# A change to a kernel

A Trainium2 kernel in raw Bass. Each change is traced through the code before it is run; then its result is given, and at the end why.

## The inputs

From the reference program:

~~~python
D_MODEL = 1024
BATCH = 1
SEQ = 1024
DEPTH = 1
DEC_BATCH = 8
DEC_SEQ = 1
PAST_LEN = 2048
PAGE_SIZE = 128
HEAD_DIM = 64
NSA_HEADS = 8
NSA_GROUPS = 2
HPG = NSA_HEADS // NSA_GROUPS
ROT_DIM = HEAD_DIM // 4
ROPE_THETA = 500000.0
CMP_BLK = 32
CMP_STRIDE = 16
CMP_HID = HEAD_DIM
SLC_BLK = 64
N_SEL = 16
WINDOW = 512
Q_BLK = 128
HG_HEADS = 4
HG_FDIM = 128
HG_IDIM = 128
HG_CHUNK = 64
D_FF = 2816
CONV_W = 3
EPS = 1e-6
NEG = -1e30
NSA_WIDTH = NSA_HEADS * HEAD_DIM
KV_WIDTH = NSA_GROUPS * HEAD_DIM
HG_FWIDTH = HG_HEADS * HG_FDIM
HG_IWIDTH = HG_HEADS * HG_IDIM
IN_SPLITS = (NSA_WIDTH, KV_WIDTH, KV_WIDTH, KV_WIDTH, KV_WIDTH, KV_WIDTH, KV_WIDTH, 3 * NSA_HEADS,
             HG_FWIDTH, HG_FWIDTH, HG_IWIDTH, HG_IWIDTH, D_MODEL, D_MODEL)
N_IN = sum(IN_SPLITS)
kernel_name = 'nsa_hgrn2_gated_hybrid_step'
~~~

The reference program's inputs, by name, type and shape:

~~~text
x_prompt: float32 [1, 1024, 1024]
x_sample: float32 [8, 1, 1024]
cache_cmp_k: float32 [1, 160, 128, 2, 64]
cache_cmp_v: float32 [1, 160, 128, 2, 64]
cache_slc_k: float32 [1, 160, 128, 2, 64]
cache_slc_v: float32 [1, 160, 128, 2, 64]
cache_win_k: float32 [1, 8, 512, 2, 64]
cache_win_v: float32 [1, 8, 512, 2, 64]
state_hgrn: float32 [1, 8, 4, 128, 128]
state_ffn_conv: float32 [1, 8, 2, 2816]
page_table: int32 [8, 16]
c_prompt: float32 [1, 1024]
c_sample: float32 [8, 1024]
ada_w: float32 [1, 1024, 6144]
ada_b: float32 [1, 6144]
norm_attn: float32 [1, 1024]
norm_ffn: float32 [1, 1024]
w_in: float32 [1, 1024, 5400]
q_gain: float32 [1, 64]
k_gain: float32 [1, 3, 64]
cmp_w1: float32 [1, 2, 2048, 64]
cmp_w2: float32 [1, 2, 64, 64]
cmp_pe: float32 [1, 2, 32, 64]
hg_lb: float32 [2, 512]
hg_norm: float32 [1, 128]
w_br_nsa: float32 [1, 512, 1024]
w_br_hg: float32 [1, 512, 1024]
w_out: float32 [1, 1024, 1024]
w_up: float32 [1, 1024, 5632]
conv_w: float32 [1, 3, 2816]
conv_b: float32 [1, 2816]
w_down: float32 [1, 2816, 1024]
~~~

## The kernel

This version passes the check below. Parts that the changes do not touch are left out, as marked.

~~~python
import math
import numpy as np
import concourse.bass as bass
import concourse.mybir as mybir
F32 = mybir.dt.float32
F32R = mybir.dt.float32r
BF16 = mybir.dt.bfloat16
I32 = mybir.dt.int32
U32 = mybir.dt.uint32
U8 = mybir.dt.uint8
ALU = mybir.AluOpType
ACT = mybir.ActivationFunctionType
AX = mybir.AxisListType
P = 128
D = 1024
KT = D // P
SEQ = 1024
NB = 8
TOK = SEQ + NB
TT = SEQ // P
CH = TOK // 3
HD = 64
NH = 8
NG = 2
# ... lines 25 to 37 left out
WIN = 512
HGH = 4
DFF = 2816
FT = DFF // P
# ... lines 42 to 52 left out
        self.kind, self.t, self.h, self.lo, self.n, self.last = kind, t, h, lo, n, last
def rows_of(t):
    return P if t < TT else NB
class Chain:
    def __init__(self, sem):
        self.sem, self.base, self.n, self.per = sem, 0, 0, None
    def link(self, eng, ins):
        self.n += 1
        ins.then_inc(self.sem, 1)
        eng.wait_ge(self.sem, self.base + self.n)
    def enter(self, i, per):
        self.before = self.base + self.n
# ... lines 65 to 71 left out
    add = np.zeros((P, 2, P), np.float32)
# ... lines 73 to 107 left out
def allocate(nc):
# ... lines 109 to 112 left out
        whole, parts = sb(name, [P, size], F32), {}
# ... lines 114 to 121 left out
    s.xT, s.xT_r = view(x, 0, KT, TOK), x_short(0, KT, TOK)
    s.h_raw, h_short = region("hT", KT * TOK)
    s.hT = h_short(0, KT, TOK)
    s.ring, s.ring_short = region("ring", 8192)
    s.work, s.work_short = region("work", 25904)
    s.ident = sb("ident", [P, P], F32)
    s.identb = sb("identb", [P, P], BF16)
    s.ones = sb("ones", [P, P], F32)
    s.add = sb("add", [P, 2, P], BF16)
# ... lines 131 to 142 left out
    s.psall = nc.alloc_psum_tensor("psall", [P, 8 * 512], F32)
    s.ps = [s.psall[:, 512 * i:512 * (i + 1)] for i in range(8)]
    s.stage_sems = []
    def sem(name):
        s.stage_sems.append(nc.alloc_semaphore(name))
        return s.stage_sems[-1]
    s.sem = sem
    s.dve_chain = Chain(nc.alloc_semaphore("dve_chain"))
# ... lines 151 to 163 left out
def wait(eng, sem, value):
    if not isinstance(value, int) or value > 0:
        eng.wait_ge(sem, value)
# ... lines 167 to 170 left out
def view(t, start, *shape):
    n = 1
    for x in shape:
        n *= x
    v = t[:, start:start + n]
    if len(shape) == 1:
        return v
    names = "abcdef"[:len(shape)]
    return v.rearrange(f"p ({' '.join(names)}) -> p {' '.join(names)}", **dict(zip(names, shape)))
def bc(ap, shape):
    return ap.to_broadcast(list(shape))
def high(eng, hi, src):
    return eng.tensor_copy(hi, src)
def low(eng, lo, src, hi):
    return eng.tensor_tensor(lo, src, hi, ALU.subtract)
def product(pe, out, w, x, first, last):
    pe.matmul(out, w[0], x[0], start=first, stop=False)
    pe.matmul(out, w[0], x[1], start=False, stop=False)
    return pe.matmul(out, w[1], x[0], start=False, stop=last)
def first_programs(s, T, norm, projections, modulation):
    x_tm = view(s.work, 0, TT + 1, D)
    rows = view(s.work, 9216, P)
# ... lines 193 to 248 left out
        s.act_chain.link(act, act.activation(logs, sums, ACT.Ln, bias=s.eps[:, 0:1], scale=1.0 / D))
# ... lines 250 to 292 left out
        ch = s.dve_chain
# ... lines 294 to 335 left out
    ch = s.dve_chain
# ... lines 337 to 343 left out
        self.hi, self.lo = ([short[g % 2](at, KT, w) for g, (_, w) in enumerate(self.groups)] for at in (0, 4096))
# ... lines 345 to 374 left out
        self.v_copied, self.v_high, self.v_low = (s.sem(f"v_{n}") for n in ("copied", "high", "low"))
# ... lines 376 to 405 left out
        self.s, self.T = s, T
        self.rows = [view(s.work, 2048 * a, CMP_STRIDE, P) for a in range(2)]
# ... lines 408 to 427 left out
        ch = self.s.dve_chain
# ... lines 429 to 432 left out
def stage_token_major(nc, s, T, first, weights, norm, modulation, splits, inputs):
# ... lines 434 to 441 left out
    NT = TT + 1
# ... lines 443 to 446 left out
    normed, turned, turn_read = s.sem("t_normed"), s.sem("t_turned"), s.sem("t_turn_read")
    copied = s.sem("t_copied")
    sent = [s.sem(f"t_sent{i}") for i in range(3)]
    sent_v = s.sem("t_sent_v")
    with nc.Block() as block:
        @block.gpsimd
        def _(pool):
            first.gpsimd(pool)
            weights.take_low(pool, 1)
            for g in (2, 3):
                pool.wait_ge(mm, (g - 1) * NT)
                weights.load(pool, g)
                weights.take_low(pool, g)
            pool.wait_ge(mm, 3 * NT)
            pool.wait_ge(turn_read, 3 * NT)
            splits.round_keys(pool, 1)
            pool.wait_ge(splits.k_round, 2)
            for part in range(2):
                splits.low_values(pool, part)
        @block.sync
        def _(sp):
# ... lines 468 to 470 left out
            for u in range(NT, 3 * NT):
# ... lines 472 to 478 left out
                if g == 1:
                    for j, (pr, sa) in enumerate(((T["p_ck"], T["s_ck"]), (T["p_cv"], T["s_cv"]), (T["p_sk"], T["s_sk"]))):
                        dst = flat(pr[0, 0, rows]) if t < TT else flat(sa[0, :, 0])
                        sp.dma_start(dst, st[0:n, j * P:(j + 1) * P]).then_inc(sent[u % 3], 16)
                else:
                    dst = flat(T["p_sv"][0, 0, rows]) if t < TT else flat(T["s_sv"][0, :, 0])
                    sp.dma_start(dst, s.vkv[0:n, t, 0, :]).then_inc(sent_v, 16)
                    if t >= TT - WIN // P:
                        rows = slice((t - TT + WIN // P) * P, (t - TT + WIN // P + 1) * P)
                        dst = flat(T["p_wk"][0, 0, rows]) if t < TT else flat(T["s_wk"][0, :, WIN - 1])
                        sp.dma_start(dst, st[0:n, 0:P]).then_inc(sent[u % 3], 16)
                        dst = flat(T["p_wv"][0, 0, rows]) if t < TT else flat(T["s_wv"][0, :, WIN - 1])
# ... lines 491 to 560 left out
        def _(act):
            ch = s.act_chain
            def evacuate(u):
# ... lines 564 to 570 left out
                else:
                    dst = s.ksT if g == 1 else s.kwT
# ... lines 573 to 626 left out
        def _(v):
# ... lines 628 to 639 left out
            for u in range(3 * NT):
# ... lines 641 to 662 left out
                dst = parts(out) if g else out[0:n, :].rearrange("p (h k d) -> p k h d", k=NG, d=HD)
                if u >= 3:
                    v.wait_ge(turned, u - 2)
                if g >= 1 and u >= NT + 3:
                    done = sum((3 if w < 2 * NT else w % NT >= TT - WIN // P)
# ... lines 668 to 691 left out
def stage_compress(nc, s, T, splits, inputs):
    R = 4096
    rows, w1, pe_rows, prompt_in = inputs.rows, inputs.w1, inputs.pe_rows, inputs.prompt_in
# ... lines 695 to 703 left out
    turned, mixed, made = s.sem("c_turned"), s.sem("c_mixed"), s.sem("c_made")
# ... lines 705 to 729 left out
    with nc.Block() as block:
        @block.sync
        def _(sp):
            for i in range(3):
                sp.dma_start(w2[0:HD, i, :], T["cmp_w2"][0, i // 2]).then_inc(w2_in, 16)
        @block.gpsimd
        def _(pool):
            splits.round_keys(pool, 0)
            pool.wait_ge(splits.k_round, 4)
            pool.wait_ge(inputs.idx_ready, 1)
            for b in range(NB):
                for a, src in enumerate((T["cache_cmp_k"], T["cache_cmp_v"])):
                    pool.wait_ge(turned, 4 * (2 * b + a) + 4)
                    pool.indirect_dma_start(
                        out=rows[a].rearrange("p t c -> p (t c)"), out_offset=None,
                        in_=src[0].rearrange("n (j t) g d -> (n j) (t g d)", t=CMP_STRIDE),
                        in_offset=bass.IndirectOffsetOnAxis(ap=s.gidx[:, b:b + 1], axis=0)).then_inc(rows_in[a], 16)
# ... lines 747 to 802 left out
        def _(act):
            act.wait_ge(pe_terms, 1)
            def lift_gelu(q, a, n):
                m = n - 1
                act.wait_ge(mixed, 2 * q + a + 1)
                wait(act, summed, 2 * q + a - 1)
                src = view(s.ps[4 + a], 0, NG, P)
                act.activation(lifted[a][0:HD, :, 0:m], src[HD:P, :, 1:n], ACT.Identity,
                               bias=pe_h[0:HD, a:a + 1]).then_inc(lift, 1)
                act.wait_ge(summed, 2 * q + a + 1)
                wait(act, made, 2 * q + a - 1)
                act.activation(act_h[a][0:HD, :, 0:m], hid[a][0:HD, :, 0:m], ACT.Gelu_apprx_tanh).then_inc(gelu, 1)
            act.wait_ge(pe_read, 2)
            splits.place_keys(act, 0, 1)
            pipeline(act, evacuate(act, lambda o, i: act.activation(o, i, ACT.Copy), evac_a, (1, 3)), lift_gelu, nothing)
        @block.vector
        def _(v):
            ch = s.dve_chain
            v.wait_ge(pe_terms, 1)
            v.tensor_copy(view(s.ring, R, 32), s.ps[6][:, 0:32]).then_inc(pe_read, 1)
            v.wait_ge(pe_terms, 2)
            v.tensor_copy(pe_h[0:HD, :], s.ps[7][0:HD, 0:2]).then_inc(pe_read, 1)
            splits.lower_keys(v, 0, 1)
            def add(q, a, n):
                m = n - 1
                v.wait_ge(lift, 2 * q + a + 1)
                wait(v, gelu, 2 * q + a - 1)
                src = view(s.ps[4 + a], 0, NG, P)
                v.tensor_tensor(hid[a][0:HD, :, 0:m], src[0:HD, :, 0:m], lifted[a][0:HD, :, 0:m],
                                ALU.add).then_inc(summed, 1)
            def place(q, a, n):
                m = n - 1
                v.wait_ge(made, 2 * q + a + 1)
                if a == 0:
                    keys = s.kcT.rearrange("p q n -> p (q n)")
                    for g in range(NG):
                        half = slice(g * HD, (g + 1) * HD)
                        last = v.tensor_copy(keys[half, bass.ds(q * P, m)], s.ps[6][half, g * P:g * P + m])
                else:
                    values = s.vc.rearrange("p q n -> p (q n)")
                    last = v.tensor_copy(values[0:m, bass.ds(q * P, P)], s.ps[7][0:m, 0:P])
                last.then_inc(placed, 1)
            pipeline(v, evacuate(v, v.tensor_copy, evac_v, (0, 2)), add, place)
def stage_prompt_attention(nc, s, T, splits):
# ... lines 847 to 853 left out
    HALF = TT // 2
# ... lines 855 to 870 left out
    turned, high_done, low_done, pv = s.sem("a_turned"), s.sem("a_high"), s.sem("a_low"), s.sem("a_pv")
    o_half, o_done, o_moved = s.sem("a_o_half"), s.sem("a_o_done"), [s.sem(f"a_o_moved_{e}") for e in "pav"]
    units, tiles, items = [], [], []
# ... lines 874 to 914 left out
    def of_items(name, after, before=None, picked=("cmp", "head")):
# ... lines 916 to 937 left out
    with nc.Block() as block:
        @block.sync
        def _(sp):
            sp.dma_start(cmp_add_f, T["c_cmp_add"]).then_inc(masks_in, 16)
            sp.dma_start(cmp_mul, T["c_cmp_mul"]).then_inc(masks_in, 16)
        @block.gpsimd
        def _(pool):
            def queries(p):
                g, cols, buf = p % 2, token_cols(p), q_split[p % 2]
                half = slice(g * HD, (g + 1) * HD)
# ... lines 948 to 1069 left out
        def _(act):
            def queries(p):
                g, cols, buf = p % 2, token_cols(p), q_split[p % 2]
                half, other = slice(g * HD, (g + 1) * HD), slice((1 - g) * HD, (2 - g) * HD)
# ... lines 1074 to 1118 left out
        def _(v):
            ch = s.dve_chain
            def queries(p):
                g, cols, buf = p % 2, token_cols(p), q_split[p % 2]
                half, other = slice(g * HD, (g + 1) * HD), slice((1 - g) * HD, (2 - g) * HD)
# ... lines 1124 to 1192 left out
def stage_decode_attention(nc, s, T, next_weights):
# ... lines 1194 to 1204 left out
    rows = view(s.work, X3, 2048)[0:ROWS]
# ... lines 1206 to 1228 left out
    turned, hi_done, lo_done, scored = (s.sem(f"d_{n}") for n in ("turned", "hi", "lo", "scored"))
# ... lines 1230 to 1240 left out
    with nc.Block() as block:
        @block.sync
        def _(sp):
            for b in range(NB):
                sp.dma_start(win_keys[b], T["cache_win_k"][0, b].rearrange("(p t) g d -> p t (g d)", t=4)).then_inc(wk_in[b // 4], 16)
            sp.dma_start(gate, T["gate_rows"].rearrange("b (h c) -> (b h) c", c=3)).then_inc(small, 16)
            sp.dma_start(own, T["c_own"]).then_inc(small, 16)
            sp.dma_start(over[0:NC_S], T["c_over"]).then_inc(small, 16)
            sp.dma_start(lower, T["c_lower"]).then_inc(small, 16)
            sp.wait_ge(q_ready, 1)
            sp.wait_ge(turned, NB + 16)
            for b in range(LATE):
                sp.dma_start(win_vals[b], T["cache_win_v"][0, b].rearrange("(p t) g d -> p t (g d)", t=4)).then_inc(wv_in, 16)
            sp.wait_ge(selected, 1)
            for b in range(LATE, NB):
                sp.dma_start(win_vals[b], T["cache_win_v"][0, b].rearrange("(p t) g d -> p t (g d)", t=4)).then_inc(wv_in, 16)
            sp.wait_ge(scored, STEPS)
            next_weights.load(sp)
        @block.gpsimd
        def _(pool):
            def gather(src, b):
                pool.indirect_dma_start(
                    out=buf[of[b]].rearrange("p t c -> p (t c)"), out_offset=None,
                    in_=src[0].rearrange("n (j t) g d -> (n j) (t g d)", t=CMP_STRIDE),
                    in_offset=bass.IndirectOffsetOnAxis(ap=s.gidx[:, b:b + 1], axis=0)).then_inc(buf_in[of[b]], 16)
            for b in range(NB):
                if b >= 2:
                    pool.wait_ge(turned, 4 * (b - 1))
                gather(T["cache_slc_k"], b)
            for b in range(NB):
                if b < BUFS:
                    pool.wait_ge(turned, NB + 4 * (b + BUFS + 1))
                else:
                    pool.wait_ge(vals_used, b - BUFS + 1)
                gather(T["cache_slc_v"], b)
# ... lines 1276 to 1372 left out
        def _(act):
            ch = s.act_chain
            exps = [0]
            def exp_rows(weights, bias, total, new):
                exps[0] += 1
                act.wait_ge(v_to_a, exps[0])
                ch.link(act, act.activation(weights, weights, ACT.Exp, bias=bias, accum_out=total))
                if new is not None:
                    ch.link(act, act.activation(new, new, ACT.Exp, bias=bias))
                act.nop().then_inc(a_to_v, 1)
            for i in range(STEPS):
                act.wait_ge(turned, i + 1)
                wait(act, scored, i - SLOTS + 1)
                act.activation(keys_hi[i % SLOTS], s.ps[6 + i % 2], ACT.Copy).then_inc(hi_done, 1)
                if i == 3:
                    exp_rows(cmp_rows[:, 0:NC_S], st[:, 1:2], st[:, 2:3], None)
                if i == 14:
                    exp_rows(rows[:, 0:512], st[:, 5:6], st[:, 6:7], st[:, 4:5])
            exp_rows(rows[:, 0:2048], st[:, 5:6], st[:, 6:7], st[:, 3:4])
        @block.vector
        def _(v):
# ... lines 1394 to 1479 left out
            for g in range(NG):
                half = slice(g * HD, (g + 1) * HD)
# ... lines 1482 to 1512 left out
            for g in range(NG):
                half = slice(g * HD, (g + 1) * HD)
# ... lines 1515 to 1520 left out
        self.hi, self.lo = s.work_short(8256, KT, P), s.work_short(9288, KT, P)
# ... lines 1522 to 1531 left out
def stage_hgrn(nc, s, T, first_weights, next_weights):
# ... lines 1533 to 1537 left out
    X = [view(s.work, 21360, SEQ), view(s.work, 22384, SEQ), view(s.ring, 4096, SEQ)]
    state = view(s.ring, 5120, NB, P)
    vb = view(s.ring, 6144, NB, P)
    S = view(s.ring, 7168, TT, P)
    AT = view(s.work, 23408, TT, P)
# ... lines 1543 to 1548 left out
    dec, dec_d, ssq, rstd, lnv = (st[:, 24 + 8 * i:32 + 8 * i] for i in range(5))
# ... lines 1550 to 1562 left out
    rstd_d_ready, rstd_ready, dec_done = s.sem("g_rstd_d"), s.sem("g_rstd"), s.sem("g_dec_done")
    o_ready, o_scaled, o_turned, o_read = (s.sem(f"g_{n}") for n in ("o", "o_scaled", "o_turned", "o_read"))
# ... lines 1565 to 1577 left out
    with nc.Block() as block:
        @block.sync
        def _(sp):
            sp.dma_start(masks_f.bitcast(I32), T["c_levels"]).then_inc(masks_in, 16)
            for h in range(HGH):
                for i, c in enumerate(kinds):
                    j = 3 * h + i
                    if j == 0:
                        continue
                    if j >= 3:
                        sp.wait_ge(projected, 3 * (j - 1))
                    sp.dma_start(raw[j % 2], w_in[:, :, c + h * P:c + (h + 1) * P]).then_inc(w_loaded[j % 2], 16)
            sp.wait_ge(projected, SLOTS * HGH)
            next_weights.load(sp, 0)
        @block.gpsimd
        def _(pool):
# ... lines 1594 to 1601 left out
            def centre(h, u):
                bp = b[h % 2][:, 0:SEQ]
                pool.wait_ge(scanned, h + 1)
                if u in (0, 1, 2):
                    wait(pool, level, OUTS * (h - 1) + 5 + u)
                    dst = X[u]
                elif u == 3:
                    pool.wait_ge(level, OUTS * h + 2)
                    dst = X[1]
                elif u == 4:
                    pool.wait_ge(kd_turned, h + 1)
                    dst = X[0]
                elif u == 5:
                    pool.wait_ge(level, OUTS * h + 4)
                    dst = X[1]
# ... lines 1617 to 1669 left out
        def _(pe):
# ... lines 1671 to 1742 left out
            def turn_output(h):
                pe.wait_ge(o_scaled, h + 1)
                for c in range(TT):
                    last = pe.transpose(s.ps[6 + c // 4][:, (c % 4) * P:(c % 4 + 1) * P], o_tm[:, c, :], s.ident[:, :])
                last.then_inc(o_turned, 1)
# ... lines 1748 to 1757 left out
        def _(act):
# ... lines 1759 to 1768 left out
            def evacuate(n):
# ... lines 1770 to 1789 left out
                if c == 2 and kind != 1:
                    act.wait_ge(evac, n + 1)
                    x, done = (b[p], sig_f) if kind == 0 else (k[1 - p], sig_g)
# ... lines 1793 to 1842 left out
        def _(v):
# ... lines 1844 to 1881 left out
            def pick(h, u):
# ... lines 1883 to 1886 left out
                dst = AT.rearrange("p c (b h m) -> p c b h m", h=2, m=m)[:, :, :, 1, :]
# ... lines 1888 to 1898 left out
            def weigh(h, u):
# ... lines 1900 to 1902 left out
                if u == 6:
                    half = x[:, 0:SEQ // 2]
# ... lines 1905 to 1979 left out
        self.hi, self.lo = ([s.ring_short(4096 * i + at, 2, KT, P) for i in range(2)] for at in (0, 2048))
# ... lines 1981 to 1995 left out
        self.hi, self.lo = ([s.ring_short(2048 * i + at, 2, 4, P) for i in range(2)] for at in (0, 1024))
# ... lines 1997 to 2001 left out
        raw, cols = self.raw[n % 2], slice(n * P, (n + 1) * P)
        for dst, src in ((raw[0:HD, 0], self.nsa[0, :, :, cols]), (raw[HD:P, 0], self.nsa[1, :, :, cols]),
                         (raw[:, 1], self.hg[:, :, cols])):
# ... lines 2005 to 2017 left out
        self.hi, self.lo = ([s.ring_short(4096 + 2048 * i + at, KT, P) for i in range(2)] + [x[:, :, cols] for x in (h_short, t_short)]
                            for at, cols in ((0, HI), (1024, LO)))
# ... lines 2020 to 2031 left out
class SecondNorm:
    def __init__(self, s):
        self.s = s
        self.cols = (slice(0, 2 * CH), slice(2 * CH, SEQ))
        self.t, self.lo = view(s.work, 0, KT, TOK), s.work_short(0, KT, TOK)
# ... lines 2037 to 2072 left out
        s, cols = self.s, self.cols[p]
# ... lines 2074 to 2076 left out
        s, cols = self.s, self.cols[p]
# ... lines 2078 to 2081 left out
        s, cols = self.s, self.cols[p]
# ... lines 2083 to 2085 left out
    def decode_columns(self, v):
        s, ch, t, part = self.s, self.s.dve_chain, self.t, self.part
        dec = slice(SEQ, TOK)
# ... lines 2089 to 2093 left out
def mix_programs(s, T, gates, branches, outs, ups, norm):
# ... lines 2095 to 2111 left out
    made, added = s.sem("w_made"), s.sem("w_added")
# ... lines 2113 to 2121 left out
    def done(j):
        return 2 * (j + 1) if j < KT else KT + j + 1
    def sync(sp):
        def load_panel(q):
            dst, i, _ = home(q)
# ... lines 2127 to 2147 left out
        for n in range(KT):
            if n < 4:
                sp.dma_start(s.xT[:, 2 * n:2 * n + 2, :], T["x_spill"][:, 2 * n:2 * n + 2, :]).then_inc(x_in[n], 16)
# ... lines 2151 to 2167 left out
        for j in range(4, 2 * KT):
            sp.wait_ge(made, done(j - 4))
# ... lines 2170 to 2185 left out
    def tensor(pe):
# ... lines 2187 to 2230 left out
        for j in range(2 * KT):
# ... lines 2232 to 2243 left out
            for c in ((0, 1) if j < KT else (2,)) if j else ():
# ... lines 2245 to 2248 left out
                wait(pe, added, i - BANKS + 1)
# ... lines 2250 to 2263 left out
    def scalar(act):
        for n in range(KT):
            for b in range(2):
                for c in range(3):
                    if (n, b, c) == (KT - 1, 1, 2):
                        act.wait_ge(gated, GATES)
                        for k in range(4):
                            act.activation(o_hi[:, k, :], o[:, k, :], ACT.Copy).then_inc(o_cut, 1)
# ... lines 2272 to 2274 left out
            if n == KT - 1:
                for k in range(4, KT):
                    act.activation(o_hi[:, k, :], o[:, k, :], ACT.Copy).then_inc(o_cut, 1)
# ... lines 2278 to 2280 left out
        for n in range(KT):
            act.wait_ge(mixed, n + 1)
            act.activation(mix_hi[:, n, :], gate[0][:, n, :], ACT.Copy).then_inc(mix_cut, 1)
# ... lines 2284 to 2290 left out
        for n in range(KT):
            act.wait_ge(added, 2 * n + 2)
# ... lines 2293 to 2295 left out
        for n in range(KT):
            act.wait_ge(added, 2 * KT + n + 1)
# ... lines 2298 to 2306 left out
    def vector(v):
        ch = s.dve_chain
# ... lines 2309 to 2311 left out
        for k in range(KT):
            v.wait_ge(o_cut, k + 1)
            low(v, o_lo[:, k, :], o[:, k, :], o_hi[:, k, :]).then_inc(o_split, 1)
# ... lines 2315 to 2321 left out
        def lower(n):
            v.wait_ge(mix_cut, n + 1)
            low(v, mix_lo[:, n, :], gate[0][:, n, :], mix_hi[:, n, :]).then_inc(mix_split, 1)
        for n in range(KT):
# ... lines 2326 to 2328 left out
            if n == KT - 1:
                v.wait_ge(panel_used, PANELS)
                finish_modulation(s, v, LATE, 6 * KT, s.ps[6])
                v.nop().then_inc(mod_read, 1)
# ... lines 2333 to 2337 left out
        def add(i, n, c):
# ... lines 2339 to 2344 left out
            if c < 2:
                last.then_inc(added, 1)
            else:
                at = s.xT[:, n, SEQ:TOK]
                ch.link(v, v.tensor_tensor(part[:, n, :], ps[:, m:CH], s.mod[:, G1 + n, 1:NB + 1], ALU.mult))
                v.tensor_tensor(at, at, part[:, n, :], ALU.add).then_inc(added, 1)
        for n in range(KT):
# ... lines 2352 to 2358 left out
            if n == 3:
                v.wait_ge(rows_turned, 1)
                v.tensor_copy(s.bufT.rearrange("p (f j b) -> p f j b", j=2, b=NB),
                              view(s.ps[4], 0, FT, NB, 2).rearrange("p f b j -> p f j b")).then_inc(rows_copied, 1)
# ... lines 2363 to 2383 left out
    mix.added, mix.banks_free, mix.rows_copied = added, MADE, rows_copied
    return mix
class UpWeights:
    def __init__(self, s, T):
        self.raw = [view(s.ring, 4096 * f + 2048, 2, KT, P) for f in range(2)]
        self.parts = [[s.ring_short(4096 * f + 2048 * i, 2, KT, P) for i in range(2)] for f in range(2)]
        rows = view(s.work, 0, KT, TOK)
        self.rows = [rows[0:2 * NB, f // 5, f % 5 * P:(f % 5 + 1) * P] for f in range(FT)]
# ... lines 2392 to 2396 left out
    def load(self, sp, f, h):
        for part in range(2):
            sp.dma_start(self.raw[h][:, part], self.w_up[:, :, bass.ds(part * DFF + f * P, P)]).then_inc(self.loaded[h], 16)
    def load_rows(self, sp):
        state = self.state[0].rearrange("b j f -> (b j) f")
        sp.dma_start(self.row_parts[0], state[:, 0:20 * P].rearrange("r (k w) -> r k w", k=4)).then_inc(self.rows_in, 16)
        sp.dma_start(self.row_parts[1], state[:, 20 * P:DFF]).then_inc(self.rows_in, 16)
    def take_high(self, v, f):
        v.wait_ge(self.loaded[f], 32)
        high(v, self.parts[f][0], self.raw[f]).then_inc(self.cut, 1)
    def take_low(self, pool, f):
        pool.wait_ge(self.cut, f + 1)
        low(pool, self.parts[f][1], self.raw[f], self.parts[f][0]).then_inc(self.split, 1)
def stage_ffn(nc, s, T, mix, up_weights, norm):
    GR = FT // 2
    w_dn = T["w_down"].rearrange("(g e p) n -> p (g e) n", e=2, p=P)
    hi, lo = s.hT, s.work_short(0, KT, TOK)
    a = [view(s.work, 12384 + 2064 * i, 2, TOK) for i in range(2)]
    aH, aL = ([s.work_short(at + 2064 * i, 2, TOK) for i in range(2)] for at in (8256, 12384))
    u = view(s.work, 16512, SEQ + 2)
    y = view(s.work, 17540, TOK)
    tails = view(s.work, 18572, FT * (NB + 2))
    bufT = s.bufT
    dec = view(s.work, 19144, KT, NB)
    rows = view(s.work, 19208, DFF)
    raw_d = view(s.work, 19208 + 2048, 2, D)
    wd = [s.work_short(19208 + 2048 * i, 2, D) for i in range(2)]
    raw_last, wd_last = view(s.ring, 2048, 2, D), [s.ring_short(2048 * i, 2, D) for i in range(2)]
    raw_u, wu, up_in, load_up = up_weights.raw, up_weights.parts, up_weights.loaded, up_weights.load
    dn_in, dn_cut = s.sem("f_dn_in"), s.sem("f_dn_cut")
    up_cut, up_split = up_weights.cut, up_weights.split
    last_in = s.sem("f_last_in")
    dn_split, a_ready = s.sem("f_dn_split"), s.sem("f_a_ready")
    u_made, v_made, d_made, added = s.sem("f_u_made"), s.sem("f_v_made"), s.sem("f_d_made"), s.sem("f_added")
    buf_out, turned, copied, out = s.sem("f_buf_out"), s.sem("f_turned"), s.sem("f_copied"), s.sem("f_out")
# ... lines 2432 to 2437 stand in the diff
            if ch:
                ch.enter(i, per)
            body(2 * i + 1, 1, True, True)
            body(2 * i + 2, 0, True, True)
        if ch:
            ch.leave(GR // 2)
        body(GR, 1, False, True)
    with nc.Block() as block:
        @block.sync
        def _(sp):
            def load_down(g):
                sp.wait_ge(d_made, 24 * g + 1)
                sp.dma_start(raw_d, w_dn[:, bass.ds(2 * g, 2), :]).then_inc(dn_in, 16)
            mix.sync(sp)
            with sp.Fori(0, GR - 1) as g:
                for h in range(2):
                    f = 2 * g + 2 + h
                    sp.wait_ge(v_made, 3 * (f - 1))
                    load_up(sp, f, h)
# ... lines 2457 to 2466 stand in the diff
            pool.dma_start(T["s_cf"][0, :, 0], T["state_ffn_conv"][0, :, 1]).then_inc(buf_out, 16)
            def low_up(f, h):
                pool.wait_ge(up_cut, f + 1)
                low(pool, wu[h][1], raw_u[h], wu[h][0]).then_inc(up_split, 1)
            def body(g, par, up, down):
                if up and down:
                    low_up(2 * g + 1, 1)
                if down:
                    pool.wait_ge(dn_cut, g)
                    low(pool, wd[1], raw_d, wd[0]).then_inc(dn_split, 1)
                if up:
                    if up != "last":
                        low_up(2 * g + 2, 0)
                    else:
                        pool.wait_ge(dn_cut, GR)
                        low(pool, wd_last[1], raw_last, wd_last[0]).then_inc(dn_split, 1)
            body(0, 0, True, False)
            with pool.Fori(0, GR // 2 - 1) as i:
                body(2 * i + 1, 1, True, True)
                body(2 * i + 2, 0, True, True)
            body(GR - 2, 1, True, True)
            body(GR - 1, 0, "last", True)
            pool.wait_ge(buf_out, 16)
        @block.tensor
        def _(pe):
            mix.tensor(pe)
            pe.sem_inc(d_made, 1)
            def body(g, par, up, down):
                for h in range(2 if up else 0):
                    f = 2 * g + h
                    pe.wait_ge(up_split, f + 1)
                    if f == 0:
                        def first(part, c, k):
                            cols = slice(c * CH, (c + 1) * CH)
                            last = product(pe, s.ps[3 * part + c][:, 0:CH], [w[:, part, k, :] for w in wu[0]],
                                           (hi[:, k, cols], lo[:, k, cols]), k == 0, k == KT - 1)
                            if k == KT - 1:
                                last.then_inc((u_made, v_made)[part], 1)
                        for part, c, free in ((0, 0, 21), (0, 1, 22), (1, 0, 24), (1, 1, 24)):
                            pe.wait_ge(mix.added, free)
# ... lines 2507 to 2518 left out
                    for part, (read, made) in enumerate(((u_read, u_made), (v_read, v_made))):
                        pe.wait_ge(read, 3 * f + 1)
                        for c in range(3):
                            cols = slice(c * CH, (c + 1) * CH)
                            for k in range(KT):
                                last = product(pe, s.ps[3 * part + c][:, 0:CH], [w[:, part, k, :] for w in wu[h]],
# ... lines 2525 to 2531 stand in the diff
                        for c in range(3):
# ... lines 2533 to 2553 stand in the diff
            mix.scalar(act)
            act.sem_inc(u_read, 1)
            act.wait_ge(mix.rows_copied, 1)
            def body(g, par, up, down):
                for h in range(2 if up else 0):
                    f = 2 * g + h
                    act.wait_ge(conv_v, f + 1)
                    for c in range(3):
                        m = CH if c < 2 else CH - NB
                        act.wait_ge(u_made, 3 * f + c + 1)
                        last = act.activation(u[:, 2 + c * CH:2 + c * CH + m], s.ps[c][:, 0:m], ACT.Copy)
                        if c < 2:
                            last.then_inc(u_read, 1)
                    ch.link(act, last)
                    act.activation(tails[:, bass.ds(10 * f, 2)], s.ps[2][:, m - 2:m], ACT.Copy)
                    ch.link(act, act.activation(tails[:, bass.ds(10 * f + 2, NB)], s.ps[2][:, m:CH], ACT.Copy))
                    act.nop().then_inc(u_read, 1)
                    tap, bias = conv[:, bass.ds(2 * FT + f, 1)], conv[:, bass.ds(3 * FT + f, 1)]
                    act.wait_ge(v_read, 3 * f + 1)
                    act.activation(y[:, 0:SEQ], u[:, 2:SEQ + 2], ACT.Identity, scale=tap, bias=bias)
                    act.activation(y[:, SEQ:TOK], tails[:, bass.ds(10 * f + 2, NB)], ACT.Identity, scale=tap,
                                   bias=bias).then_inc(conv_a, 1)
# ... lines 2576 to 2581 stand in the diff
            mix.vector(v)
            ch.link(v, v.memset(u[:, 0:2], 0.0))
            v.memset(dec, 0.0)
            def cut_up(f, h, times):
                v.wait_ge(up_in[h], 32 * times)
                v.wait_ge(v_made, 3 * (f - 1))
                high(v, wu[h][0], raw_u[h]).then_inc(up_cut, 1)
            v.sem_inc(v_read, 1)
            v.sem_inc(conv_v, 1)
            v.sem_inc(added, 2)
            def convolve(f):
                v.wait_ge(conv_a, f + 1)
                taps = [conv[:, bass.ds(j * FT + f, 1)] for j in range(2)]
                ch.link(v, v.scalar_tensor_tensor(out=y[:, 0:SEQ], in0=u[:, 1:SEQ + 1], scalar=taps[1],
                                                  in1=y[:, 0:SEQ], op0=ALU.mult, op1=ALU.add))
                v.scalar_tensor_tensor(out=y[:, 0:SEQ], in0=u[:, 0:SEQ], scalar=taps[0], in1=y[:, 0:SEQ],
                                       op0=ALU.mult, op1=ALU.add)
                yd = y[:, SEQ:TOK]
                ch.link(v, v.scalar_tensor_tensor(out=yd, in0=bufT[:, bass.ds(16 * f + NB, NB)], scalar=taps[1],
# ... lines 2601 to 2619 stand in the diff
                if down and up:
                    v.wait_ge(dn_in, 16 * g)
                    v.wait_ge(d_made, 24 * (g - 1) + 1)
                    high(v, wd[0], raw_d).then_inc(dn_cut, 1)
                if up:
                    convolve(2 * g)
                    hidden(2 * g, 0, par)
                    if more:
                        cut_up(2 * g + 2, 0, g + 2)
                    else:
                        v.wait_ge(last_in, 16)
                        v.wait_ge(v_made, 3 * (FT - 1))
                        high(v, wd_last[0], raw_last).then_inc(dn_cut, 1)
                    convolve(2 * g + 1)
                if down:
                    for n in range(KT):
                        for c in range(3):
                            m = CH if c < 2 else CH - NB
                            ps = s.ps[6 + (3 * n + c) % 2]
                            v.wait_ge(d_made, 24 * (g - 1) + 3 * n + c + 2)
                            if c == 2:
                                ch.link(v, v.tensor_tensor(dec[:, n, :], dec[:, n, :], ps[:, m:CH], ALU.add))
# ... lines 2642 to 2648 stand in the diff
                ch.enter(i, 2 * (8 + KT))
                body(2 * i + 1, 1, True, True)
                body(2 * i + 2, 0, True, True)
            ch.leave(GR // 2 - 1)
            body(GR - 2, 1, True, True)
            body(GR - 1, 0, True, True, more=False)
# ... lines 2655 to 2702 stand in the diff
        self.x = view(s.work, 12384, KT, TOK)
        self.scaled, self.hi_ready, self.dec_ready = (s.sem(f"n1_{n}") for n in ("scaled", "hi", "dec"))
        self.ready = s.sem("n1_ready")
        self.spilled = [s.sem(f"n1_spilled{i}") for i in range(KT // 2)]
    def spill(self, sp, T):
        for i in range(KT // 2):
            sp.dma_start(T["x_spill"][:, 2 * i:2 * i + 2, :], self.s.xT[:, 2 * i:2 * i + 2, :]).then_inc(self.spilled[i], 16)
# ... lines 2710 to 2712 left out
    def take_high(self, act, k):
        act.wait_ge(self.scaled, k + 1)
        act.activation(self.s.hT[:, k, 0:SEQ], self.x[:, k, 0:SEQ], ACT.Copy).then_inc(self.hi_ready, 1)
# ... lines 2716 to 2720 left out
    def decode_columns(self, v):
        s, ch, dec = self.s, self.s.dve_chain, slice(SEQ, TOK)
        x = self.x[:, :, dec]
        ch.link(v, v.tensor_tensor(x, x, s.A1[:, :, 1:NB + 1], ALU.mult))
        ch.link(v, v.tensor_tensor(x, x, s.mod[:, SH1:SH1 + KT, 1:NB + 1], ALU.add))
        ch.link(v, high(v, s.hT[:, :, dec], x))
        low(v, s.xT_r[:, :, dec], x, s.hT[:, :, dec]).then_inc(self.dec_ready, 1)
class Modulation:
    def __init__(self, s, T):
# ... lines 2730 to 2732 left out
        self.panel = [view(s.ring, 4096 * i, KT, 512) for i in range(2)] + [view(s.h_raw, 4096 * i, KT, 512) for i in range(2)]
        self.rows = [view(s.work, at, 512) for at in (9472, 9984, 8192, 8704)]
# ... lines 2735 to 2737 left out
        self.summed, self.moved, self.turned = s.sem("m_summed"), s.sem("m_moved"), s.sem("m_turned")
    def load(self, sp, p, h):
        ks, c = slice(4 * h, 4 * h + 4), self.chunk[p] * P
# ... lines 2741 to 2748 left out
    def move(self, act, p):
        act.wait_ge(self.summed, p + 1)
        act.activation(self.rows[p][0:NB + 1, :], self.acc[p], ACT.Copy).then_inc(self.moved, 1)
    def turn(self, pe, p):
        pe.wait_ge(self.moved, p + 1)
        for i in range(4):
            last = pe.transpose(self.columns[p][:, 9 * i:9 * i + 9], self.rows[p][0:NB + 1, i * P:(i + 1) * P],
                                self.s.ident[0:NB + 1, 0:NB + 1])
        last.then_inc(self.turned, 1)
    def finish(self, v, p, panels):
        first = self.chunk[p]
        v.wait_ge(self.turned, p + panels)
        finish_modulation(self.s, v, first, first + 4 * panels, self.s.ps[(0, 0, 1, 5)[p]])
def program(nc, T):
# ... lines 2763 to 2769 left out
    recycle(nc, s)
    forget_weights = ForgetWeights(s, T)
    stage_decode_attention(nc, s, T, forget_weights)
    gate_weights = GateWeights(s, T)
    stage_hgrn(nc, s, T, forget_weights, gate_weights)
# ... lines 2775 to 2781 stand in the diff
        "w_br_nsa", "w_br_hg", "w_out", "w_up", "conv_w", "conv_b", "w_down"]
_OUTS = [("y_prompt", (1, SEQ, D)), ("y_sample", (NB, 1, D)),
         ("p_ck", (1, 1, SEQ, NG, HD)), ("p_cv", (1, 1, SEQ, NG, HD)), ("p_sk", (1, 1, SEQ, NG, HD)),
         ("p_sv", (1, 1, SEQ, NG, HD)), ("p_wk", (1, 1, WIN, NG, HD)), ("p_wv", (1, 1, WIN, NG, HD)),
         ("p_hg", (1, 1, HGH, P, P)), ("p_cf", (1, 1, 2, DFF)),
         ("s_ck", (1, NB, 1, NG, HD)), ("s_cv", (1, NB, 1, NG, HD)), ("s_sk", (1, NB, 1, NG, HD)),
         ("s_sv", (1, NB, 1, NG, HD)), ("s_wk", (1, NB, WIN, NG, HD)), ("s_wv", (1, NB, WIN, NG, HD)),
         ("s_hg", (1, NB, HGH, P, P)), ("s_cf", (1, NB, 2, DFF))]
# ... lines 2790 to 2793 left out
    arrays, T = {}, {}
# ... lines 2795 to 2798 left out
        T[name] = nc.dram_tensor(f"in_{name}", a.shape, mybir.dt.from_np(a.dtype), kind="ExternalInput").ap()
    for name, shape in _OUTS:
        T[name] = nc.dram_tensor(f"out_{name}", shape, F32, kind="ExternalOutput").ap()
# ... lines 2802 to 2811 left out
~~~

## The check

Each version is built for the chip and then run in the instruction-level simulator with its race detector on. The run must end, and the outputs must be finite and agree with the reference within bounds. A version can fail by a data race, a semaphore race, a deadlock, NaN or inf, wrong values, a read of memory that it has not written, or a refusal by the build. The simulator fills memory that was never written with NaN and refuses most reads of bytes that still belong to an earlier tile. The race detector takes semaphore waits and drains, with what follows from them, as order. Queue order serves between TensorE's matmuls and transposes, except in the row-tile case below; on another engine it does not order a compute instruction's write after an earlier compute instruction's read, whatever the distance. It also counts as data races, when nothing orders them, two engines on one PSUM bank and 32-partition quadrant, reads included; two matmuls from different row tiles of one tiling mode into one bank and quadrant; and two Pool instructions in which different Q7 cores both read or both write the same 16 partitions, the cores being counted from each operand's start partition. A wait on an engine's compute instruction covers its earlier compute instructions. Most reads of SBUF or PSUM bytes last written under another tensor's name are refused, padding included.

## Change 1, to the kernel above

~~~diff
--- before.py
+++ after.py
@@ -2432,6 +2432,15 @@
     u_read, v_read, silu_done, conv_a, conv_v = (s.sem(f"f_{n}") for n in ("u_read", "v_read", "silu", "conv_a", "conv_v"))
     conv = s.conv[:, :, :].rearrange("p j f -> p (j f)")
     x = s.xT
+    TURNS, HALF = (FT + 3) // 4, TT // 2
+    y_out = [view(s.ring, 4096 + 1024 * i, TT, P) for i in range(4)]
+    y_dec = view(s.work, 16512, D)[0:NB]
+    y_turned, y_copied, y_copied_v = s.sem("o_turned"), s.sem("o_copied"), s.sem("o_copied_v")
+    dec_done, dec_turned, dec_copied, dec_copied_v = (s.sem(f"o_dec_{n}") for n in ("done", "turned", "copied", "copied_v"))
+    sent = [s.sem(f"o_sent{i}") for i in range(4)]
+    finished = lambda n: 24 * (GR - 1) + 3 * n + 5
+    def y_banks(n):
+        return s.psall[:, 1024 * (n % 2):1024 * (n % 2) + 1024].rearrange("p (t c) -> p t c", t=TT)
     def groups(eng, body, per=None, ch=None):
         body(0, 0, True, False)
         with eng.Fori(0, GR // 2) as i:
@@ -2457,10 +2466,26 @@
                 load_down(g)
             sp.wait_ge(v_made, 3 * (FT - 1))
             sp.dma_start(raw_last, w_dn[:, 2 * GR - 2:2 * GR, :]).then_inc(last_in, 16)
-            sp.wait_ge(copied, (FT + 3) // 4)
-            sp.dma_start(T["p_cf"][0, 0], rows[0:2, :]).then_inc(out, 16)
-            sp.dma_start(T["s_cf"][0, :, 1], rows[2:2 + NB, :]).then_inc(out, 16)
-            sp.wait_ge(out, 32)
+            y_prompt = T["y_prompt"][0].rearrange("(t p) c -> p t c", p=P)
+            def send(n, tiles):
+                sp.dma_start(y_prompt[:, tiles, n * P:(n + 1) * P], y_out[n % 4][:, tiles, :]).then_inc(sent[n % 4], 16)
+            for n in range(KT - 1):
+                sp.wait_ge(y_copied, 2 * n + 2)
+                send(n, slice(0, TT))
+                if n == KT - 3:
+                    sp.wait_ge(copied, TURNS)
+                    sp.dma_start(T["p_cf"][0, 0], rows[0:2, :]).then_inc(out, 16)
+                    sp.dma_start(T["s_cf"][0, :, 1], rows[2:2 + NB, :]).then_inc(out, 16)
+            sp.wait_ge(y_copied, 2 * KT - 1)
+            send(KT - 1, slice(0, HALF))
+            sp.wait_ge(y_copied_v, 1)
+            send(KT - 1, slice(HALF, TT))
+            sp.wait_ge(dec_copied, 1)
+            sp.wait_ge(dec_copied_v, 1)
+            sp.dma_start(T["y_sample"][:, 0], y_dec).then_inc(out, 16)
+            for b in range(4):
+                sp.wait_ge(sent[b], 48 if b == 3 else 32)
+            sp.wait_ge(out, 48)
         @block.gpsimd
         def _(pool):
             mix.gpsimd(pool)
@@ -2525,7 +2550,6 @@
                                                (hi[:, k, cols], lo[:, k, cols]), k == 0, k == KT - 1)
                             last.then_inc(made, 1)
                 if down:
-                    weights = wd if up else wd_last
                     pe.wait_ge(dn_split, g)
                     pe.wait_ge(a_ready, 2 * g)
                     for n in range(KT):
@@ -2533,21 +2557,46 @@
                             cols = slice(c * CH, (c + 1) * CH)
                             pe.wait_ge(added, 24 * (g - 1) + 3 * n + c + 1)
                             for e in range(2):
-                                last = product(pe, s.ps[6 + (3 * n + c) % 2][:, 0:CH], [w[:, e, n * P:(n + 1) * P] for w in weights],
+                                last = product(pe, s.ps[6 + (3 * n + c) % 2][:, 0:CH], [w[:, e, n * P:(n + 1) * P] for w in wd],
                                                (aH[1 - par][:, e, cols], aL[1 - par][:, e, cols]), e == 0, e == 1)
                             last.then_inc(d_made, 1)
             body(0, 0, True, False)
             for g in range(1, GR):
                 body(g, g % 2, True, True)
-            body(GR, 1, False, True)
-            pe.wait_ge(added, 24 * GR + 2)
-            for f in range(FT):
-                if f % 4 == 0 and f >= 8:
-                    pe.wait_ge(copied, f // 4 - 1)
-                last = pe.transpose(s.ps[6 + f // 4 % 2][0:NB + 2, (f % 4) * P:(f % 4 + 1) * P],
-                                    tails[:, f * 10:(f + 1) * 10], s.ident[:, :])
-                if f % 4 == 3 or f == FT - 1:
-                    last.then_inc(turned, 1)
+            def turn_tails(q):
+                wait(pe, copied, q)
+                for f in range(4 * q, min(4 * q + 4, FT)):
+                    last = pe.transpose(s.ps[5][0:NB + 2, (f % 4) * P:(f % 4 + 1) * P], tails[:, f * 10:(f + 1) * 10],
+                                        s.ident[:, :])
+                last.then_inc(turned, 1)
+            def turn_output(n):
+                pe.wait_ge(added, finished(n))
+                wait(pe, y_copied, 2 * (n - 1))
+                for t in range(TT):
+                    last = pe.transpose(y_banks(n)[:, t, :], x[:, n, t * P:(t + 1) * P], s.ident[:, :])
+                    if t % HALF == HALF - 1:
+                        last.then_inc(y_turned, 1)
+            pe.wait_ge(dn_split, GR)
+            pe.wait_ge(a_ready, FT)
+            for n in range(KT):
+                for c in range(3):
+                    cols = slice(c * CH, (c + 1) * CH)
+                    pe.wait_ge(added, 24 * (GR - 1) + 3 * n + c + 1)
+                    for e in range(2):
+                        last = product(pe, s.ps[6 + (3 * n + c) % 2][:, 0:CH], [w[:, e, n * P:(n + 1) * P] for w in wd_last],
+                                       (aH[0][:, e, cols], aL[0][:, e, cols]), e == 0, e == 1)
+                    last.then_inc(d_made, 1)
+                if n < TURNS:
+                    turn_tails(n)
+                if n:
+                    turn_output(n - 1)
+            turn_output(KT - 1)
+            pe.wait_ge(copied, TURNS)
+            pe.wait_ge(dec_done, 1)
+            for n in range(KT):
+                last = pe.transpose(s.ps[4 + n // 4][0:NB, n % 4 * P:(n % 4 + 1) * P], x[:, n, SEQ:TOK], s.ident[:, :])
+                if n % 4 == 3:
+                    last.then_inc(dec_turned, 1)
         @block.scalar
         def _(act):
             ch = s.act_chain
@@ -2576,6 +2625,25 @@
                     act.wait_ge(conv_v, f + 2)
                     act.activation(y, y, ACT.Silu).then_inc(silu_done, 1)
             groups(act, body, 8, ch)
+            def copy_tails(q):
+                act.wait_ge(turned, q + 1)
+                cols = slice(512 * q, min(512 * q + 512, DFF))
+                act.activation(rows[0:NB + 2, cols], s.ps[5][0:NB + 2, 0:cols.stop - cols.start], ACT.Copy).then_inc(copied, 1)
+            def copy_output(n, half):
+                act.wait_ge(y_turned, 2 * n + half + 1)
+                tiles = slice(HALF * half, HALF * half + HALF)
+                act.activation(y_out[n % 4][:, tiles, :], y_banks(n)[:, tiles, :], ACT.Copy).then_inc(y_copied, 1)
+            for n in range(KT):
+                if n < TURNS:
+                    copy_tails(n)
+                if n:
+                    wait(act, sent[(n - 1) % 4], 16 * ((n - 1) // 4))
+                    for half in range(2):
+                        copy_output(n - 1, half)
+            act.wait_ge(sent[3], 16)
+            copy_output(KT - 1, 0)
+            act.wait_ge(dec_turned, 1)
+            act.activation(y_dec[:, 0:512], s.ps[4][0:NB, :], ACT.Copy).then_inc(dec_copied, 1)
         @block.vector
         def _(v):
             ch = s.dve_chain
@@ -2601,19 +2669,26 @@
                                                   in1=yd, op0=ALU.mult, op1=ALU.add))
                 v.scalar_tensor_tensor(out=yd, in0=bufT[:, bass.ds(16 * f, NB)], scalar=taps[0], in1=yd,
                                        op0=ALU.mult, op1=ALU.add).then_inc(conv_v, 1)
+            def hide(f, h, par, c):
+                cols = slice(c * CH, (c + 1) * CH)
+                if c == 0:
+                    v.wait_ge(silu_done, f + 1)
+                v.wait_ge(v_made, 3 * f + c + 1)
+                last = v.tensor_tensor(a[par][:, h, cols], y[:, cols], s.ps[3 + c][:, 0:CH], ALU.mult)
+                if c < 2:
+                    last.then_inc(v_read, 1)
+                else:
+                    ch.link(v, last)
+                    v.nop().then_inc(v_read, 1)
+            def hidden_high(h, par):
+                ch.link(v, high(v, aH[par][:, h, :], a[par][:, h, :]))
+            def hidden_low(h, par):
+                low(v, aL[par][:, h, :], a[par][:, h, :], aH[par][:, h, :]).then_inc(a_ready, 1)
             def hidden(f, h, par):
-                whole, hi, lo = (t[par][:, h, :] for t in (a, aH, aL))
-                v.wait_ge(silu_done, f + 1)
                 for c in range(3):
-                    cols = slice(c * CH, (c + 1) * CH)
-                    v.wait_ge(v_made, 3 * f + c + 1)
-                    last = v.tensor_tensor(whole[:, cols], y[:, cols], s.ps[3 + c][:, 0:CH], ALU.mult)
-                    if c < 2:
-                        last.then_inc(v_read, 1)
-                ch.link(v, last)
-                v.nop().then_inc(v_read, 1)
-                ch.link(v, high(v, hi, whole))
-                low(v, lo, whole, hi).then_inc(a_ready, 1)
+                    hide(f, h, par, c)
+                hidden_high(h, par)
+                hidden_low(h, par)
             def body(g, par, up, down, more=True):
                 if up and down:
                     cut_up(2 * g + 1, 1, g + 1)
@@ -2642,7 +2717,14 @@
                             at = x[:, n, c * CH:c * CH + m]
                             v.scalar_tensor_tensor(out=at, in0=ps[:, 0:m], scalar=s.mod[:, G2 + n, 0:1], in1=at,
                                                    op0=ALU.mult, op1=ALU.add).then_inc(added, 1)
-                if up:
+                        if not more and n in (2, 3, 4):
+                            if n == 2:
+                                hide(2 * g + 1, 1, par, c)
+                            elif (n, c) == (3, 1):
+                                hidden_high(1, par)
+                            elif (n, c) == (4, 1):
+                                hidden_low(1, par)
+                if up and more:
                     hidden(2 * g + 1, 1, par)
             body(0, 0, True, False)
             with v.Fori(0, GR // 2 - 1) as i:
@@ -2655,48 +2737,12 @@
             body(GR, 1, False, True)
             v.wait_ge(added, 24 * GR + 2)
             ch.link(v, v.tensor_tensor(dec, dec, s.mod[:, G2:G2 + KT, 1:NB + 1], ALU.mult))
-            ch.link(v, v.tensor_tensor(x[:, :, SEQ:TOK], x[:, :, SEQ:TOK], dec, ALU.add))
-            for g in range((FT + 3) // 4):
-                n = min(4, FT - 4 * g) * P
-                v.wait_ge(turned, g + 1)
-                v.tensor_copy(rows[0:NB + 2, 512 * g:512 * g + n], s.ps[6 + g % 2][0:NB + 2, 0:n]).then_inc(copied, 1)
-def stage_output(nc, s, T):
-    y = [view(s.ring, 1024 * i, D) for i in range(2)]
-    turned, done = s.sem("o_turned"), [s.sem("o_done_v"), s.sem("o_done_a")]
-    sent = [s.sem(f"o_sent{i}") for i in range(2)]
-    with nc.Block() as block:
-        @block.tensor
-        def _(pe):
-            for t in range(TT + 1):
-                n = rows_of(t)
-                for half in range(2):
-                    g = 2 * t + half
-                    wait(pe, done[half], t - 3)
-                    for j in range(4):
-                        last = pe.transpose(s.ps[g % 8][0:n, j * P:(j + 1) * P],
-                                            s.xT[:, 4 * half + j, t * P:t * P + n], s.ident[:, :])
-                    last.then_inc(turned, 1)
-        def copy_half(eng, copy, half):
-            for t in range(TT + 1):
-                n = rows_of(t)
-                eng.wait_ge(turned, 2 * t + half + 1)
-                wait(eng, sent[t % 2], 16 * (t // 2))
-                copy(y[t % 2][0:n, 512 * half:512 * (half + 1)], s.ps[(2 * t + half) % 8][0:n, :]).then_inc(done[half], 1)
-        @block.vector
-        def _(v):
-            copy_half(v, v.tensor_copy, 0)
-        @block.scalar
-        def _(act):
-            copy_half(act, lambda o, i: act.activation(o, i, ACT.Copy), 1)
-        @block.sync
-        def _(sp):
-            for t in range(TT + 1):
-                for half in range(2):
-                    sp.wait_ge(done[half], t + 1)
-                dst = T["y_prompt"][0, t * P:(t + 1) * P] if t < TT else T["y_sample"][:, 0]
-                sp.dma_start(dst, y[t % 2][0:rows_of(t), :]).then_inc(sent[t % 2], 16)
-            for b in range(2):
-                sp.wait_ge(sent[b], 16 * len(range(b, TT + 1, 2)))
+            v.tensor_tensor(x[:, :, SEQ:TOK], x[:, :, SEQ:TOK], dec, ALU.add).then_inc(dec_done, 1)
+            v.wait_ge(y_turned, 2 * KT)
+            v.wait_ge(sent[3], 16)
+            v.tensor_copy(y_out[3][:, HALF:TT, :], y_banks(KT - 1)[:, HALF:TT, :]).then_inc(y_copied_v, 1)
+            v.wait_ge(dec_turned, 2)
+            v.tensor_copy(y_dec[:, 512:D], s.ps[5][0:NB, :]).then_inc(dec_copied_v, 1)
 class FirstNorm:
     def __init__(self, s):
         self.s = s
@@ -2775,7 +2821,6 @@
     branches, outs, ups, norm = BranchWeights(s, T), OutWeights(s, T), UpWeights(s, T), SecondNorm(s)
     mix = mix_programs(s, T, gate_weights, branches, outs, ups, norm)
     stage_ffn(nc, s, T, mix, ups, norm)
-    stage_output(nc, s, T)
 _INS = ["x_prompt", "x_sample", "cache_cmp_k", "cache_cmp_v", "cache_slc_k", "cache_slc_v", "cache_win_k",
         "cache_win_v", "state_hgrn", "state_ffn_conv", "page_table", "c_prompt", "c_sample", "ada_w", "ada_b",
         "norm_attn", "norm_ffn", "w_in", "q_gain", "k_gain", "cmp_w1", "cmp_w2", "cmp_pe", "hg_lb", "hg_norm",
~~~

### Trace

1. The hunks, in order (FT=22, GR=11, KT=TT=8, CH=344, TOK=1032, D=1024).
 - Setup: TURNS=6, HALF=4; `y_out` at ring 4096 to 8192 in four pieces of 1024; `y_dec` at work 16512 to 17536, 8 partitions; eleven semaphores; `finished(n)`; `y_banks` = banks 0,1 or 2,3.
 - Sync: the output DMAs now leave from this block; final waits are sent[0..2]=32, sent[3]=48, out=48.
 - PE: the group-11 down product is written out, with tail transposes into bank 5, output transposes into banks 0 to 3, and decode transposes into banks 4 and 5.
 - ACT: copies tails into `rows`, banks into `y_out`, and bank 4 into `y_dec`.
 - DVE: `hidden` is cut into `hide`, `hidden_high`, `hidden_low`, spread over n=2..4 of the last up-and-down body; final copies added.
 - `stage_output` and its call are removed.

2. Does the split `hidden` keep its order? In body(10, 0, True, True, more=False), `convolve(21)` comes before the down loop. At n=2, `hide(21,1,0,c)` waits silu_done 22 and v_made 64+c. ACT's Silu waits conv_v 23, which is the initial 1 plus 22 convolutions, so `convolve(21)` supplies it. PE makes v for f=21 before its own down products of that body. `hidden_high` at (3,1) follows the link in `hide` c=2, and `hidden_low` at (4,1) follows the link in `hidden_high`. Nothing in the new waits points forward.

3. Can the earlier writes of a[0], aH[0], aL[0] meet a PE read? Body 10's down uses `aH[1 - par]`=aH[1]. The set aH[0] held group 8, whose products ran in body 9. There DVE's last wait was d_made 24*8+21+2+2=217, which is the initial 1 plus all 216 products through group 8. Those reads are over.

4. Do the chain counts in the Fori still match `2 * (8 + KT)`=32? Per body, two convolutions with the two links each implied by that constant, two `hidden` calls at two links each (`hide` c=2 and `hidden_high`), and 8 links for dec at c=2 give 16. Two bodies give 32. The last bodies run after `ch.leave`.

5. PE's last group. `pe.wait_ge(dn_split, GR)` is the pool's "last" increment; `pe.wait_ge(a_ready, FT)` is 22, reached at (4,1) of DVE body 10, which depends only on PE's body 10. The former call had par=1, so aH[1-par]=aH[0], the same as now. The other bodies with `down` all have `up`, so plain `wd` matches. `added` starts at 2; product index i waits i+1, so items 0 to i-2 are evacuated, correct for the two banks 6 and 7.

6. Is bank 5 free for `turn_tails(0)`? Its last reader is `hide` c=2 for f=21, which precedes `hidden_low` on DVE and so a_ready 22. Round q waits copied q. Tails of f=20,21 are written by ACT before conv_a, from which a_ready follows. At q=5 two transposes fill 256 columns and ACT reads cols 2560 to 2816, also 256.

7. Do banks 0 to 3 collide? Banks 0 to 2 were last read by ACT for u before conv_a 22; bank 3 by DVE `hide` c=0. All lead to a_ready. `turn_output(m)` waits y_copied 2(m-1), both halves of m-2; for m=7 that is 12. Each half is exactly one 2 KiB bank, so ACT reads the first while PE writes the second. At the end ACT reads bank 2, DVE bank 3, PE writes 4 and 5. The Trainium skill's PSUM page calls only the same bank and quadrant a collision, so this is clean.

8. Is x complete when transposed? finished(0)=245: 2 plus 240 items plus three. finished(7)=266=2+264, the whole total. Prompt columns end at 688+336=1024. The later decode add touches 1024 to 1031 only, and PE reads those after `dec_done`.

9. Does `rows` (work 19208 to 22024) overwrite live down weights? It overlaps wd[0] at 19208 and raw_d from 21256. copy_tails(0) waits turned 1, which is a PE transpose after every read of `wd`; final products use `wd_last` in ring 0 to 4096. The DVE and pool work on wd leads to dn_split 10 and 11, and load_down stops at g=9, whose load DVE awaited. `dec` ends at 19208, where rows begins.

10. Does `y_out` hit live bytes? Ring 4096 to 8192 held the h=1 up weights, last used at f=21. The first write waits y_turned 1, after those matmuls. Loads stop at f=21 and were awaited. Reuse: m=4,5,6 wait sent[m%4] 16; ACT and DVE both wait sent[3] 16 for m=7.

11. Can sent[3]=16 be met by a mix? Send(3) gives the first 16. The first half of send(7) issues only after y_copied 15, itself after ACT saw 16. DVE's wait is therefore met by send(3) alone. Two DMAs then share the semaphore, which the DMA page warns about, but only the full 48 is awaited. `out` has three DMAs and is awaited at 48.

12. `y_dec` lies over u (16512 to 17538), below y at 17540. ACT writes after dec_turned 1, hence after dec_done and all of DVE's u reads; ACT's own reads precede conv_a. DVE writes the other half after dec_turned 2. Both halves are written before the DMA, by `dec_copied` and `dec_copied_v`.

13. Is there a cycle? PE n=5 waits copied 5, then `turn_output(4)` waits y_copied 6. ACT writes tile 4 after sent[0] 16, whose send needs y_copied 2. SP waits copied 6 after send(5), and ACT gives it at n=5. y_copied ends at 14+1=15=2*KT-1; y_turned ends at 16. DVE finishes all `added` increments before its wait on y_turned. No loop forms.

14. Layout: `(t p) c -> p t c` with channels n*128 places row t*128+p of the transposed tile correctly. Decode transposes give [8,128] at columns n*128. All PSUM writes are fp32, by PE.

15. Live semaphores grow by six (eleven for five). The total cannot be formed because allocations are left out. The same goes for clashes of "o_" names.

16. Weighing: every printed count closes. The riskiest access is ACT's write of `rows` over the down weights during the last product, closed by `act.wait_ge(turned, q + 1)` behind PE's last `wd` read. Remaining risk sits in the unseen semaphore budget. A pass is forecast.

Verdict before the run: it passes the check (chance of passing: 88 in 100).

### Result

The version failed with a data race.

~~~text
RaceCondition: Single-core race (core 0)
READ(work) without proper synchronization with prior op WRITE(work) which is Activation instruction #1209, but this READ is only synchronized with Activation instructions through #1208.
Prior Instruction I-21236 : ACT Activation wait:S[f_conv_v]>=R[Activation_tmp_21233] out=[dt.float32@work_set+17540:[[25904, 128], [1, 1032]]] in=[dt.float32@work_set+17540:[[25904, 128], [1, 1032]], 0, 1, 0] func=ActivationFunctionType.Silu  update:S[f_silu]++1
Current Instruction I-22449 : DVE TensorTensor wait:S[f_v_made]>=66 out=[dt.float32@work_set+14104:[[25904, 128], [1, 344]]] in=[dt.float32@work_set+18228:[[25904, 128], [1, 344]], dt.float32@psall_set+2560:[[4096, 128], [1, 344]]] op=AluOpType.mult  update:S[dve_chain]++1
~~~

## Trying a fix

The message pairs the Activation write #1209, the in-place `Silu` on `y` (work 17540, 1032 columns), with a Vector multiply whose wait is `f_v_made` 66 = 3*21+2+1. That is `hide(21, 1, 0, 2)`: it reads `y` at 18228 = 17540+688 and bank 5. Its known Activation order ends at #1208, before the `Silu`. Change 1 put the three slices in separate turns of the down loop, but kept `v.wait_ge(silu_done, f + 1)` under `if c == 0:`. Between that wait and slice 2 now stand `d_made` waits, evacuations and the `dec` link; formerly the slices were adjacent. By queue order the old wait should still hold, so likely the detector does not carry it that far. A repair must give each slice its own `silu_done` wait; `hide` serves all callers and cures slice 1 too.

~~~diff
--- before.py
+++ after.py
@@ -2672,6 +2672,5 @@
             def hide(f, h, par, c):
                 cols = slice(c * CH, (c + 1) * CH)
-                if c == 0:
-                    v.wait_ge(silu_done, f + 1)
+                v.wait_ge(silu_done, f + 1)
                 v.wait_ge(v_made, 3 * f + c + 1)
                 last = v.tensor_tensor(a[par][:, h, cols], y[:, cols], s.ps[3 + c][:, 0:CH], ALU.mult)
~~~

Each slice now waits for the count 22 that the named Silu supplies, in the form that slice 0 already had and passed with. No semaphore count or space changes, and the repeated wait is met once slice 0 has passed, so no cycle arises. The risk is that the loss of order has a cause other than the distance of the wait, or that the final copies hide a second fault. A pass is somewhat more likely than not. Chance of passing: 62 in 100.

The patched version deadlocked.

~~~text
DeadlockException: Deadlock detected!
simulate(): machine quiescent with 29 timeline(s) still parked — deadlock:
  core 0 I-12492: parked on SemWait { wait: SyncWait { sync_type: semaphore, id: 239, ant_name: Some("o_copied"), wait_mode: sem_ge_imm, wait_value: Some(2), wait_reg: None }, receive_overhead_ns: 0 }
  core 0 I-20411: parked on SemWait { wait: SyncWait { sync_type: semaphore, id: 224, ant_name: Some("f_a_ready"), wait_mode: sem_ge_imm, wait_value: Some(22), wait_reg: None }, receive_overhead_ns: 12 }
  core 0 I-21240: parked on SemWait { wait: SyncWait { sync_type: semaphore, id: 230, ant_name: Some("f_turned"), wait_mode: sem_ge_imm, wait_value: Some(1), wait_reg: None }, receive_overhead_ns: 8 }
  core 0 I-21242: parked on DeviceAcquire { device: Engine { engine: Activation, component: WAIT_STAGE }, role: OTHER, parts: DeviceParts { mask: 65535, mode: 0 } }
[cut]
~~~

### A second try, on top of the first

The first try's cause was wrong: the old wait was never lost, it was never reached. PE is parked on `f_a_ready` 22, behind the group-9 products whose last wait, `added` 240, needs the evacuation at n=7, c=0; so DVE is past n=4 without `hidden_low`. In change 1 `if not more and n in (2, 3, 4):` stands at 24 columns, the body of `for n`, while `at = ...` stands at 28, the body of `for c`. The test therefore runs once per n with c left at 2. Only `hide(21, 1, 0, 2)` runs, without the `c == 0` wait (the race), and (3, 1) and (4, 1) never match, so `a_ready` stays 21; ACT and SP wait behind PE, and the list is cut. The block must move into the c loop; the first patch is taken back.

~~~diff
--- before.py
+++ after.py
@@ -2672,5 +2672,6 @@
             def hide(f, h, par, c):
                 cols = slice(c * CH, (c + 1) * CH)
-                v.wait_ge(silu_done, f + 1)
+                if c == 0:
+                    v.wait_ge(silu_done, f + 1)
                 v.wait_ge(v_made, 3 * f + c + 1)
                 last = v.tensor_tensor(a[par][:, h, cols], y[:, cols], s.ps[3 + c][:, 0:CH], ALU.mult)
@@ -2717,11 +2718,11 @@
                             v.scalar_tensor_tensor(out=at, in0=ps[:, 0:m], scalar=s.mod[:, G2 + n, 0:1], in1=at,
                                                    op0=ALU.mult, op1=ALU.add).then_inc(added, 1)
-                        if not more and n in (2, 3, 4):
-                            if n == 2:
-                                hide(2 * g + 1, 1, par, c)
-                            elif (n, c) == (3, 1):
-                                hidden_high(1, par)
-                            elif (n, c) == (4, 1):
-                                hidden_low(1, par)
+                            if not more and n in (2, 3, 4):
+                                if n == 2:
+                                    hide(2 * g + 1, 1, par, c)
+                                elif (n, c) == (3, 1):
+                                    hidden_high(1, par)
+                                elif (n, c) == (4, 1):
+                                    hidden_low(1, par)
                 if up and more:
                     hidden(2 * g + 1, 1, par)
~~~

All three slices of f=21 are now made at n=2, slice 0 first with its wait on 22, and `hidden_high` and `hidden_low` run at (3, 1) and (4, 1), which brings `a_ready` to 22. The block lies after `ch.leave`, so no loop count changes. What follows on PE, ACT and SP has not yet run: tail turns, output copies and the shared `sent[3]` could hide a second fault, but their printed counts close. A pass is likely. Chance of passing: 87 in 100.

The patched version passed the check.

The run confirms that the patch cures the fault: with the block in the c loop, all three `hide` slices and both cuts are issued, and the run ends; on a chip it was not run. Restoring `if c == 0:` gives up nothing, and the interleaving stays. Try 1's "in the form that slice 0 already had and passed with" is false for f=21, where slice 0 was never issued; so is its "cures slice 1 too". For the same reason its "Change 1 put the three slices in separate turns of the down loop" is false, and its "A repair must give each slice its own `silu_done` wait" does not hold: one wait ahead of slice 0 serves all three once slice 0 is issued. Its "so no cycle arises" did not rule out the endless wait that the next run showed.

## Why change 1 failed

The deciding rule, that unsynchronised engines need a semaphore between them, is in the Trainium skill's overview. Before the change, `hidden` issued `v.wait_ge(silu_done, f + 1)` without a condition, ahead of its three multiplies, and queue order then held all of them behind it. Inside `if c == 0:` the wait protects them only if slice 0 is issued first.

The second run's rule is that a wait on a count that no remaining instruction can raise never ends. A chip would be harmed: `y` may be read before or during Silu, and the run would then hang.

The trace in hindsight. Step 2 went wrong. It says "At n=2, `hide(21,1,0,c)` waits silu_done 22" and "`hidden_high` at (3,1)", assuming that the block ran inside the c loop. Running the printed loop by hand for n=2, 3, 4, with c=2 after the loop, would have shown one `hide` and no cut.

Step 1's "spread over n=2..4 of the last up-and-down body" carries the same misreading. Step 5's "reached at (4,1)" is false. Steps 6 and 7 rest on a_ready 22 and, in step 7, on a `hide` c=0 for f=21 that is never issued. The "No loop forms" of step 13 misses PE's endless wait, which the first try's run showed; its "DVE finishes all `added` increments" is false because the last group's products are never issued, and "every printed count closes" in step 16 falls with it, as does its "Remaining risk sits in the unseen semaphore budget". Step 13's final values for `y_copied` and `y_turned` are likewise never reached in change 1. Step 4's 32 still holds, because the faulty block is reached only after `ch.leave`. In the patched version the counts of steps 5 and 13 are reached.

To carry over. When a change threads per-c work into a nested loop, compare the indentation of the new block with the loop body and list the (n, c) pairs that really execute. Then check that a wait guarded by `c == 0` is issued and that the final semaphore counts are still reached.
